# A change to a kernel

A Trainium2 kernel in raw Bass. Each change is traced through the code before it is run; then its result is given, and at the end why.

## The inputs

From the reference program:

~~~python
D_MODEL = 1024
BATCH = 1
SEQ = 512
DEPTH = 1
CHUNK = 64
N_META = 16
N_HEADS = 8
HEAD_DIM = 64
V_HEAD_DIM = 2 * HEAD_DIM
ATT_QK = N_HEADS * 2 * HEAD_DIM
ATT_V = N_HEADS * V_HEAD_DIM
CONV_CH = D_MODEL
CONV_K = 31
D_FF = 2816
FFN_CONV_K = 3
QB = 128
NEG_INF = -1e30
IN_COLS = 2 * ATT_QK + ATT_V + 2 * CONV_CH + 2 * D_MODEL
DEPTH_2 = 2
EXPAND = 2
D_MIX = EXPAND * D_MODEL
D_CONV = D_MIX // 2
D_RET = D_MIX - D_CONV
CONV_GROUPS = 8
CONV_K_2 = 3
RET_HEADS = 8
RET_HEAD_DIM = D_RET // RET_HEADS
CHUNK_2 = 128
ROPE_BASE = 10000.0
NORM_EPS = 1e-6
IN_COLS_2 = 4 * D_CONV + 4 * D_RET
_drawn_inputs = setup_inputs
def setup_inputs(seed=0):
    out = dict(first_inputs(seed))
    for name, value in second_inputs(seed + 1).items():
        if name != "x":
            out[name + "_2"] = value
    return out
def setup_inputs(seed=0):
    import zlib
    import numpy as np
    out = dict(_drawn_inputs(seed))
    spreads = {}
    factors = {'conv_ln_b': 3.718}
    for name, (base, spread) in spreads.items():
        noise = np.random.default_rng([zlib.crc32(name.encode()), seed]).standard_normal(out[name].shape)
        drawn = base * np.exp(spread * noise) if base else spread * noise
        out[name] = __import__('jax').numpy.asarray(drawn.astype(out[name].dtype))
    for name, factor in factors.items():
        out[name] = (out[name] * factor).astype(out[name].dtype)
    return out
~~~

## The kernel

This version passes the check below. Parts that the changes do not touch are left out, as marked.

~~~python
import concourse.bass as bass
from concourse import mybir
from contextlib import ExitStack
class Count:
    def __init__(self, sem):
        self.sem, self.n = sem, 0
    def up(self, by):
        self.n += by
        return (self, self.n)
def flat(tokens):
    for t in tokens:
        if isinstance(t, list):
# ... lines 13 to 18 left out
    def put(self, after, emit, mark=True):
# ... lines 20 to 28 left out
        for after, emit, sem, by in self.ops:
# ... lines 30 to 41 left out
):
# ... lines 43 to 57 left out
    NFF = 22
# ... lines 59 to 62 left out
    with ctx:
# ... lines 64 to 160 left out
        def mm(after, o, w, m, start, stop_, mark=False):
            return pe.put(after, lambda e: e.matmul(o, w, m, start=start, stop=stop_), mark)
        def mm_on(after, o, w, m, start, stop_, mark=False):
            return pe.put(after, lambda e: e.matmul(o, w, m, start=start, stop=stop_, skip_group_check=True), mark)
        def tr(after, o, i, mark=False):
# ... lines 166 to 172 left out
        def ts(after, o, a, s1, op0, s2=None, op1=None):
# ... lines 174 to 182 left out
        def rsqrt_steps(after, o, v, a):
# ... lines 184 to 186 left out
            for _ in range(3):
# ... lines 188 to 194 left out
        def rsqrt(after, o, v, a):
            steps = rsqrt_steps(after, o, v, a)
            while True:
                try:
                    next(steps)
# ... lines 200 to 208 left out
        free = [[] for _ in range(8)]
# ... lines 210 to 238 left out
        GATES_BY_SEVEN, VALUES_BY_SEVEN = range(4, 11), (5, 7, 9)
        first_ffn = len(plan)
        for a, b in GROUPS:
            for j in range(a, b):
                unit(cols(w_up[0], 256 * j), BY_K if j == 0 else SEVEN if j in GATES_BY_SEVEN else BY_COL)
                unit(cols(w_up[0], FF + 256 * j), SEVEN if j in VALUES_BY_SEVEN else BY_COL)
# ... lines 245 to 247 left out
        turns = [[n != 1 or ss_ is not SEVEN for n in range(len(ss_))] for _, ss_ in plan]
# ... lines 249 to 283 left out
        before = [max((r for r in range(s) if place[r] == place[s]), default=None) for s in range(len(slots))]
# ... lines 285 to 329 left out
        def split_hi(s):
            u, box, _ = slots[s]
# ... lines 332 to 386 left out
        def tick(n):
            beat[0] += 1
            for f in posts.pop(beat[0], []):
# ... lines 390 to 394 left out
        def products(slot, ks, xh, xl, xtok, dst, after, first, last, base=0):
            hi, lo, t_w = slot
            token = None
            for n, k in enumerate(ks):
                for c, parts in enumerate(dst):
                    wh, wl = hi[:, base + n, 128 * c:128 * c + 128], lo[:, base + n, 128 * c:128 * c + 128]
                    for i, (w, m) in enumerate(((wh, xh), (wh, xl), (wl, xh))):
                        for j, (o, a, b) in enumerate(parts):
                            begins = first and n == 0 and i == 0
# ... lines 404 to 406 left out
                            if begins and j == 0:
# ... lines 408 to 412 left out
                            t = mm(wait, o, w, m[:, k, a:b], begins, ends, mark=end)
# ... lines 414 to 421 left out
        ring = [0, 3]
        def next_pair():
            p = ring[0] % ring[1]
            ring[0] += 1
# ... lines 426 to 439 left out
        def two_tiles(parts, xh, xl, xtok):
            zd, ks = parts
            after = [claim(*banks) for _, _, banks in zd]
            for i, k in enumerate(ks):
                t = list(products(take(), k, xh, xl, xtok, [d for _, d, _ in zd], after, i == 0, i == len(ks) - 1))
                done(t[1])
                loose_run(loose_step[0])
            return [(z, t[c], banks) for c, (z, _, banks) in enumerate(zd)]
# ... lines 448 to 455 left out
        def loose_run(n):
            for _ in range(min(n, len(loose))):
                loose.pop(0)()
        def seven(dst, banks, after, hook, direct, summed_, used, width=256):
# ... lines 460 to 510 left out
        def whole():
# ... lines 512 to 547 left out
            def warm(n):
                for _ in range(n):
# ... lines 550 to 603 left out
            def first_part(c, part, k):
                zd = pairs[2 * c:2 * c + 2]
                tok = [[xh[q][f] for q in range(part + 1)] for f in range(KT)]
                t = list(products(first_slot[c], [k], NHI, NLO, tok, [d[part:part + 1] for _, d, _ in zd],
                                  [claim(b[part]) if k == 0 else None for _, _, b in zd], k == 0, k == 7, base=k % 4))
# ... lines 609 to 766 left out
            def turn_values():
                h, t_vt = pending.pop(0)
# ... lines 769 to 893 left out
            ring[0] += 1
# ... lines 895 to 1056 left out
            ring[1] = 4
            vset([], nst[:, 0:1], 1.0)
            quarters = [(f, q) for f in range(1, KT) for q in range(4)]
            def attention_step(i):
# ... lines 1061 to 1092 left out
                for _ in range(EARLY[i] if i < len(EARLY) else QUARTERS[r] if i < 31 else len(quarters)):
                    if quarters:
                        conv_out_quarter(*quarters.pop(0))
# ... lines 1096 to 1101 left out
                if r == 2 and h >= 2:
                    for _ in norm[0]:
# ... lines 1104 to 1111 left out
            ring[0] = 0
            lead = {"zd": [pair_dst(TQ) for _ in range(2)]}
            def lead_out(*ks):
                for k in ks:
                    if k % 4 == 0:
                        lead["slot"] = take(0)
                    lead["t"] = list(products(lead["slot"], [k], MHI, MLO, mtok, [d for _, d, _ in lead["zd"]],
                                              [claim(*b) if k == 0 else None for _, _, b in lead["zd"]], k == 0, k == 7, base=k % 4))
# ... lines 1120 to 1138 left out
            for _ in norm[0]:
# ... lines 1140 to 1164 left out
            lead_out(6)
            for n, ((z0, d0, b0), (z1, d1, b1)) in enumerate([lead["zd"]] * 2):
                lead["t", n] = list(products(lead["slot"], [7], MHI, MLO, [None] * 7 + [last_tok[n]], [d0[n:n + 1], d1[n:n + 1]], [None] * 2, False, True, base=3))
            lead["t"] = [[lead["t", n][c] for n in range(2)] for c in range(2)]
            mtok[7] = last_tok
            done(lead["t"][1][1])
            split(len(ready))
            SQF = [at(f"sqf{i}", [128, TQ], F, o_v + 2080 * i) for i in range(2)]
            SUM = at("sum", [128, TQ], F, o_v + 4160)
            SUM2 = at("sum2", [128, TQ], F, o_v + 6240)
            DGF = at("dgf", [128, 5, 128], F, o_v + 8320)
            o_zr = o_t + 1024
            ZR = [at(f"zr{i}", [128, 516], F, o_zr + 2080 * i) for i in range(5)]
            Y = [at(f"y{i}", [128, T2], F, o_zr + 10400 + 2048 * i) for i in range(5)]
            SHI, SLO, SF = [[at(f"{n}{i}", [128, 4, 258], dt, o_c + 32768 + 8256 * i + o) for i in range(4)]
                            for n, dt, o in (("shi", R, 0), ("slo", R, 4128), ("sf", F, 4128))]
            SPAN = [slice(0, 258), slice(256, TQ)]
            ntok, sq_used, t_sum2 = [None] * KT, [None, None], [None]
            def add_square(f, src, after):
                n = src.shape[1]
                a = act([after, sq_used[f % 2]], SQF[f % 2][:, 0:n], src, ACT.Square)
                if f == 0:
                    sq_used[0] = t_sum2[0] = dv.put([a], lambda e: e.tensor_copy(SUM[:, 0:n], SQF[0][:, 0:n]))
                else:
                    sq_used[f % 2] = t_sum2[0] = tt([a, t_sum2[0]], SUM[:, 0:n], SUM[:, 0:n], SQF[f % 2][:, 0:n], ALU.add)
                return a
            for j in range(4):
                if j == 0:
                    zs = [(z, lead["t"][c], banks) for c, (z, _, banks) in enumerate(lead["zd"])]
                else:
                    zs = two_tiles(([pair_dst(TQ), pair_dst(TQ)], HALVES), MHI, MLO, mtok)
                for c, (z, t, banks) in enumerate(zs):
                    f = 2 * j + c
                    a = tt([t], H[:, f, Q0:T1], H[:, f, Q0:T1], z, ALU.add)
                    release(a, *banks)
                    w = cv[:, f, WFFN:WFFN + 1]
                    b = act([a, t_vec], NHI[:, f, 0:TQ], H[:, f, Q0:T1], ACT.Copy, scale=w)
                    d = stt([b], NLO[:, f, 0:TQ], H[:, f, Q0:T1], w, NHI[:, f, 0:TQ].bitcast(F), ALU.mult, ALU.subtract)
                    ntok[f] = [b, d]
                    add_square(f, H[:, f, Q0:T1], a)
            FAR = at("far", [128, 192], F, o_t)
            o_cs = o_t + 5120 + 8192 + 8192 + 4096 + 4096 + 4160
            COS, SIN = at("cos", [128, T2], F, o_cs), at("sin", [128, T2], F, o_cs + 2048)
            TB = [at(f"tb{i}", [128, T2], F, o_zr + 20640 + 2048 * i) for i in range(4)]
            TI = at("ti", [128, T2], I32, o_zr + 20640 + 2048 * 4)
            AHI = at("ahi", [128, 8, T2], R, o_c)
            ALO = at("alo", [128, 8, T2], R, o_c + 16384)
            AF = at("af", [128, 8, T2], F, o_c + 16384)
            c_pos = Count(sem("pos"))
            t_pos = sp.dma([ntok], TI, positions_2[0].unsqueeze(0).to_broadcast([128, T2]), c_pos)
            st = {}
            def ffn_stats():
                for t, n in enumerate(SIZES):
                    tk = mm([t_sum2[0]], P[0:n, t:t + 1], SUM[:, 128 * t:128 * t + n], ones[:, 0:1], True, True, mark=True)
                tz = vset([], nx[:, 0:5], 1.0)
                a = ts([tk, tz], nx[:, 0:4], P[:, 0:4], 1.0 / D, ALU.mult, EPS, ALU.add)
                b = ts([a], nx[0:2, 4:5], P[0:2, 4:5], 1.0 / D, ALU.mult, EPS, ALU.add)
                t = rsqrt([a, b], rcol[:, 0:5], nx[:, 0:5], na[:, 0:5])
                st["d"] = [ts([t], DGF[0:n, i, 0:n], ident[0:n, 0:n], rcol[0:n, i:i + 1], ALU.mult) for i, n in enumerate(SIZES)]
            def ffn_broadcast():
                places = [P[:, 0:128], P[:, 128:256], P[:, 1024:1152], P[:, 1152:1280], P[:, 770:772]]
                for i, n in enumerate(SIZES):
                    tk = mm([st["d"][i]], places[i], ones[0:n, :], DGF[0:n, i, 0:n], True, True, mark=True)
                a = act([tk], rbc[:, 0:256], P[:, 0:256], ACT.Copy)
                a = act([a], rbc[:, 256:512], P[:, 1024:1280], ACT.Copy)
                st["r"] = act([a], rbc[:, 512:514], P[:, 770:772], ACT.Copy)
            zr_used, y_used, t_gate = [None] * 5, [None] * 5, {}
            nth = [0]
            later = []
            scaled = [False]
            def next_y():
                n = nth[0] % 5
                nth[0] += 1
                return n
            def up_out(z, t, banks, j, atok, jl):
                n = next_y()
                if scaled[0]:
                    a = act([t, zr_used[n]], ZR[n][:, 0:TQ], z, ACT.Copy)
                else:
                    a = tt([t, st["r"], zr_used[n]], ZR[n][:, 0:TQ], z, rbc[:, 0:TQ], ALU.mult)
# ... lines 1245 to 1262 stand in the diff
                    c = stt([b], y, z(1), cf[:, 44 + j:45 + j], y, ALU.mult, ALU.add)
                    c = stt([c], y, z(2), cf[:, 88 + j:89 + j], y, ALU.mult, ALU.add)
                    zr_used[n] = up["c", j] = c
                def meet():
                    if j < NFF:
                        t_gate[j] = (n, act([up["c", j]], y, y, ACT.Silu))
                    else:
                        g, tg = t_gate[j - NFF]
                        a = tt([up["c", j], tg], AF[:, jl, :], Y[g], Y[n], ALU.mult)
                        y_used[n] = y_used[g] = a
                        up["f", j] = a
                def high():
                    if j >= NFF:
                        up["h", j] = act([up["f", j]], AHI[:, jl, :], AF[:, jl, :], ACT.Copy)
                def rest():
                    if j >= NFF:
                        d = tt([up["h", j]], ALO[:, jl, :], AF[:, jl, :], AHI[:, jl, :].bitcast(F), ALU.subtract)
                        atok[jl] = [up["h", j], d]
                if steps:
                    step()
                later.append([taps, meet, high, rest])
            up = {}
            def step():
                for stages in list(later):
                    stages.pop(0)()
                    if not stages:
                        later.remove(stages)
            t_tab = []
            PARTS = (6.28125, 0.0019378662109375, -2.562999725341797e-06, 3.958120942115784e-09, 1.0253376273028358e-11)
            tb = {}
            table_steps = []
            def chain(o, i, s1, op0, s2=None, op1=None):
                table_steps.append(lambda: tb.update(t=ts([tb["t"], t_cst], o, i, s1, op0, s2, op1)))
            def tables():
                table_steps.append(lambda: tb.update(t=dv.put([t_pos], lambda e: e.tensor_copy(TB[0], TI))))
                chain(TB[0], TB[0], cst[:, 0:1], ALU.mult)
                magic = 12582912.0
                chain(TB[1], TB[0], 0.15915494309189535, ALU.mult, magic, ALU.add)
                chain(TB[1], TB[1], -magic, ALU.add)
                for c in PARTS:
                    table_steps.append(lambda c=c: tb.update(t=stt([tb["t"]], TB[0], TB[1], -c, TB[0], ALU.mult, ALU.add)))
                chain(TB[0], TB[0], 3.1415925, ALU.min, -3.1415925, ALU.max)
                def sines():
                    t_tab.append(act([tb["t"]], SIN, TB[0], ACT.Sin, scale=cst[:, 1:2]))
                    tb["t"] = act([tb["t"]], TB[2], TB[0], ACT.Sin, scale=0.5)
                table_steps.append(sines)
                table_steps.append(lambda: None)
                table_steps.append(lambda: tb.update(t=stt([tb["t"]], TB[2], TB[2], -2.0, TB[2], ALU.mult, ALU.mult)))
                table_steps.append(lambda: t_tab.append(ts([tb["t"]], COS, TB[2], 1.0, ALU.add)))
            a = tt([t_vec], wfp, cv[:, :, WFIN], cv[:, :, PRE], ALU.mult)
            b = tt([t_vec], wf2, cv[:, :, WFIN], cv[:, :, WFIN], ALU.mult)
            t_w = [a, b]
            xtok = [None] * KT
            s_two = [None]
            def last_sum(f, after):
                a = act([after, sq_used[f % 2]], SQF[f % 2][:, 0:T2], H[:, f, NM:T1], ACT.Square)
                if f == 0:
                    t_sum2[0] = dv.put([a], lambda e: e.tensor_copy(SUM[:, 0:T2], SQF[0][:, 0:T2]))
                    s_two[0] = sq_used[0] = ts([a], SUM2[:, 0:T2], SQF[0][:, 0:T2], wf2[:, 0:1], ALU.mult)
                else:
                    t_sum2[0] = tt([a, t_sum2[0]], SUM[:, 0:T2], SUM[:, 0:T2], SQF[f % 2][:, 0:T2], ALU.add)
                    s_two[0] = sq_used[f % 2] = stt([a, s_two[0]], SUM2[:, 0:T2], SQF[f % 2][:, 0:T2], wf2[:, f:f + 1], SUM2[:, 0:T2],
                                                    ALU.mult, ALU.add)
            t_hsum = {}
            def down_out(f, z, t, banks):
                hx = H[:, f, NM:T1]
                t_hsum[f] = tt([t], hx, hx, z, ALU.add)
                release(t_hsum[f], *banks)
            def down_parts(f):
                hx, w = H[:, f, NM:T1], wfp[:, f:f + 1]
                b = act([t_hsum[f], t_w], NHI[:, f, 0:T2], hx, ACT.Copy, scale=w)
                d = stt([b], NLO[:, f, 0:T2], hx, w, NHI[:, f, 0:T2].bitcast(F), ALU.mult, ALU.subtract)
                xtok[f] = [b, d]
            stok = [None] * 4
            def scale_tokens_again(read):
                x = [[NF[:, 4 * r:4 * r + 4, SPAN[c]] for c in range(2)] for r in range(2)]
                tk = {}
                def scaled_(f):
                    tk["f", f] = stt([read, st["r"]], NF[:, f, 0:TQ], H[:, f, Q0:T1], cv[:, f, WFFN:WFFN + 1], rbc[:, 0:TQ], ALU.mult, ALU.mult)
                def sum_(i, a, b, op, after):
                    tk["s", i] = tt([read, after], SF[i], a, b, op)
                def high(f):
                    tk["h", f] = act([tk["f", f]], NHI[:, f, 0:TQ], NF[:, f, 0:TQ], ACT.Copy)
                def low(f):
                    d = tt([tk["h", f], [tk["s", i] for i in range(4)]], NLO[:, f, 0:TQ], NF[:, f, 0:TQ], NHI[:, f, 0:TQ].bitcast(F), ALU.subtract)
                    ntok[f] = [tk["h", f], d]
                def sum_high(i):
                    tk["sh", i] = act([tk["s", j] for j in range(4)], SHI[i], SF[i], ACT.Copy, scale=-1.0 if i == 0 else 1.0)
                def sum_low(i):
                    if i == 0:
                        d = stt([tk["sh", i]], SLO[i], SF[i], -1.0, SHI[i].bitcast(F), ALU.mult, ALU.subtract)
                    else:
                        d = tt([tk["sh", i]], SLO[i], SF[i], SHI[i].bitcast(F), ALU.subtract)
                    stok[i] = [tk["sh", i], d]
                first = [lambda f=f: scaled_(f) for f in range(KT)]
                first += [lambda: sum_(1, x[0][0], x[0][1], ALU.subtract, [tk["f", f] for f in range(4)]),
                          lambda: sum_(2, x[1][1], x[0][1], ALU.subtract, [tk["f", f] for f in range(8)]),
                          lambda: sum_(0, SF[1], x[1][1], ALU.add, tk["s", 1]),
                          lambda: sum_(3, SF[0], x[1][0], ALU.subtract, tk["s", 0])]
                first += [lambda: high(0), lambda: high(1)]
                for f in range(KT):
                    first += [lambda f=f: low(f)] + ([lambda f=f: high(f + 2)] if f + 2 < KT else [])
                rest = [lambda: sum_high(1), lambda: sum_high(2)]
                for i, j in ((1, 0), (2, 3), (0, None), (3, None)):
                    rest += [lambda i=i: sum_low(i)] + ([lambda j=j: sum_high(j)] if j is not None else [])
                return first + rest
            for g, (ja, jb) in enumerate(GROUPS):
                atok = [None] * 8
                ring[1] = 2 if g else 4
                far[0] = 3 if g else 2
                for j in range(ja, jb):
                    if j == 0:
# ... lines 1375 to 1387 stand in the diff
                            ffn_broadcast()
                            for n in range(2):
                                up_out(*zs[n], n, atok, n)
                        up_out(*v, NFF + 2 * j + c, atok, 2 * (j - ja) + c)
                loose_run(len(loose))
                fill(taken[0] + 3)
                read = (pe.count, pe.count.n)
                while later:
                    step()
                if g == len(GROUPS) - 1:
                    t_far = sp.dma([zr_used, y_used, read], FAR, decay, Count(sem("far")))
                between = scale_tokens_again(read) if g == 0 else table_steps
# ... lines 1400 to 1406 stand in the diff
                        zd[j] = [bank_dst(2 * p), bank_dst(2 * p + 1)], claim(2 * p), claim(2 * p + 1)
                    t = list(products(take(), range(n * i, n * i + n), AHI, ALO, atok, [d for _, d, _ in zd[j][0]], zd[j][1:], i == 0, i == 1))
                    done(t[1])
                    for _ in range(min(4 if i == 0 and j < 2 else 6, len(between))):
                        between.pop(0)()
                    last = g == len(GROUPS) - 1
                    loose_run(4 if last else 2)
                    if i == 1:
                        loose.extend([lambda f=2 * j + c, z=z, t=t[c], banks=banks: down_out(f, z, t, banks)
                                      for c, (z, _, banks) in enumerate(zd[j][0])])
                        if last:
                            loose.extend([lambda f=2 * j + c: down_parts(f) for c in range(2)])
                            loose.extend([lambda f=2 * j + c: last_sum(f, t_hsum[f]) for c in range(2)])
                if g < len(GROUPS) - 1:
                    fill(taken[0] + 3)
                    loose_run(len(loose))
                assert not between
                scaled[0] = True
            loose_run(len(loose))
            MXH = at("mxh", [128, 16, T2], R, o_c)
            THI = [at(f"thi{i}", [128, 4, 256], R, o_c + 8192 * i) for i in range(4)]
            TLO = [at(f"tlo{i}", [128, 4, 256], R, o_c + 8192 * i + 4096) for i in range(4)]
            TF = [at(f"tf{i}", [128, 4, 256], F, o_c + 8192 * i + 4096) for i in range(4)]
            XW = [at(f"xw{i}", [128, 4, 256], F, o_c + 32768 + 8192 + 4096 * i) for i in range(2)]
            MXL = at("mxl", [128, 16, T2], R, o_c + 32768)
            MXF = at("mxf", [128, 16, T2], F, o_c + 32768)
            off = [o_t]
            def temp(name, shape, dt=F, size=None):
                a = off[0]
                n = 4
                for q in shape[1:]:
                    n *= q
                off[0] += size or n
                return at(name, shape, dt, a)
            OSC, VSC = [at(n, [128, 4, NH], F, o_t + 768 + 128 * i) for i, n in enumerate(("osc", "vsc"))]
            off[0] += 1024
            SW = [temp(f"sw{i}", [128, T2]) for i in range(2)]
            KTK = at("ktk", [128, 3, 128], F, off[0] - 4096)
            STATE = at("state", [128, 3, 128], F, off[0] - 4096 + 1536)
            QR = [temp(f"qr{i}", [128, T2]) for i in range(2)]
            KR = [temp(f"kr{i}", [128, T2]) for i in range(2)]
            VTK = temp("vtk", [128, 4, 256])
            ZT = [at(f"zt{i}", [128, T2], F, off[0] + 2048 * i) for i in range(2)]
            SZ = temp("sz", [128, 4, 256])
            OX = at("ox", [128, KT, T2], F, o_t + 5120)
            SD = temp("sd", [128, 4, 128])
            off[0] += 2048
            XA = [temp(f"xa{i}", [128, T2]) for i in range(2)]
            DG2 = at("dg2", [128, 8, 128], F, off[0] - 4096)
            PA = [temp(f"pa{i}", [128, TQ], size=2080) for i in range(2)]
            assert off[0] == o_cs
            R2 = at("r2", [128, T2], F, o_cs + 4096)
            RB = rbc[:, 0:T2]
            OUT = at("outs", [128, 4, D], F, o_nlo)
            PBC = at("pbc", [128, D], F, o_nhi)
            c_pbc = Count(sem("pbc"))
            c_out = [Count(sem(f"out{i}")) for i in range(5)]
            RC = ast.rearrange("p a b -> p (a b)")
            JK = ones_d
            CAUSAL = FAR[:, 0:128].unsqueeze(1).to_broadcast([128, 4, 128])
            GROW, FALL = [FAR[:, c:c + 32].rearrange("p (t h) -> p t h", h=NH) for c in (128, 160)]
            t_x = list(t_hsum.values())
            sd_used = []
            def columns(after, src, bank, c0):
                for t in range(4):
                    tk = mm([after] + claim(bank), P[:, 512 * bank + c0 + t:512 * bank + c0 + t + 1],
                            src[:, 128 * t:128 * t + 128], ones[:, 0:1], True, True, mark=True)
                return tk
            def diagonals(after, r, base):
                return [ts([after], DG2[:, base + t, :], ident, r[:, t:t + 1], ALU.mult) for t in range(4)]
            def spread(toks, base, bank):
                for t in range(4):
                    tk = mm([toks[t]] + claim(bank), P[:, 512 * bank + 128 * t:512 * bank + 128 * t + 128], ones, DG2[:, base + t, :], True, True, mark=True)
                return tk
            def layer(l):
                def stats():
                    zc = 3584 + (256 if l else 0)
                    k1 = columns([t_sum2[0]], SUM3 if l else SUM, 7, zc - 3584)
                    k2 = columns([s_two[0]], SUM2, 7, 4) if l == 0 else None
                    t = ts([k1, k2], nx[:, 0:4], P[:, zc:zc + 4], 1.0 / D, ALU.mult, EPS, ALU.add)
# ... lines 1487 to 1529 left out
                def token_sums():
# ... lines 1531 to 1533 left out
                    def scaled(i):
# ... lines 1535 to 1559 left out
                    steps = [lambda: scaled(0), lambda: scaled(1), negative] + [lambda n=n: first(n) for n in range(4)] + [third, second] + \
                        [lambda n=n: fourth(n) for n in range(4)]
                    steps.append(lambda: parts(1))
                    for i, j in ((1, 2), (2, 0), (0, 3)):
                        steps += [lambda j=j: parts(j), lambda i=i: lows(i)]
                    return steps + [lambda: lows(3)]
# ... lines 1566 to 1580 left out
                for p in range(4):
# ... lines 1582 to 1591 left out
                    for name, dst, bb in (("q", QR, b1), ("k", KR, b2)):
                        if p:
                            def hook(m):
                                tick(2)
                                if m == 1 and carried:
                                    carried.pop()()
# ... lines 1598 to 1763 left out
                    if (l, p) == (1, 0):
                        later_by = {0: 2, 3: 2, 6: 2, 13: 2, 15: 2, 17: 2, 20: 2}
                        carried.append(pieces.pop(27))
# ... lines 1767 to 1802 left out
                    for n, kind in enumerate("xcbz"):
# ... lines 1804 to 1819 left out
                        if (l, p, n) == (1, 0, 0):
                            zd = [bank_dst(b) for b in sets[0][:2]]
                            for k in range(KT):
# ... lines 1823 to 1826 left out
                                t = list(products(slot, [k], NHI, NLO, xtok, [d for _, d, _ in zd],
                                                  [claim(*b) for _, _, b in zd], k == 0, k == 7, base=k % 4))
# ... lines 1829 to 1833 left out
                            for c, (z, _, b) in enumerate(zd):
# ... lines 1835 to 1838 left out
                        steps = [x_out, c_out, b_out, z_out]["xcbz".index(kind)]
                        for pair in zip(*[steps(c, t[c], fs[c]) for c in range(2)]):
# ... lines 1841 to 1860 left out
            def mix_out(mtok, mix_high, mix_low, after):
                extra_free.extend(after)
                for j, banks in enumerate(([4, 5], [0, 1], [2, 3])):
                    if j == 0:
# ... lines 1865 to 1868 left out
                        for i, n in enumerate((0, 2, 3, 1)):
# ... lines 1870 to 1872 left out
                            for k in range(4 * n, 4 * n + 4):
                                t = list(products(slot, [k], MXH, MXL, mtok, [d for _, d, _ in zs], [claim(b) for b in banks],
# ... lines 1875 to 1878 left out
                        zs = [(z, t[c], b) for c, (z, _, b) in enumerate(zs)]
# ... lines 1880 to 1888 left out
                held = [take() for _ in range(4)]
# ... lines 1890 to 1953 left out
                for _ in scales(0, 4):
# ... lines 1955 to 1978 left out
            def halves_qk():
                means, scales, rows, renew = [between[n] for n in ("means", "scales", "rows", "renew")]
                held = [take(0) for _ in range(3)]
# ... lines 1982 to 1988 left out
                for n in range(2):
                    if n == 0:
# ... lines 1991 to 1993 left out
                        steps = scales(1, 6)
                        next(steps)
                        held.append(take(0))
                        next(steps)
                        for f in range(7, 10):
                            renew(0, f, steps)
                            next(steps, None)
# ... lines 2001 to 2041 left out
            def last_out(mtok, mix_split):
# ... lines 2043 to 2052 left out
                for k in range(13):
                    for _ in range(4):
# ... lines 2055 to 2061 left out
                last = [take() for _ in range(3)]
# ... lines 2063 to 2091 left out
        def _(eng):
            pe.play(eng)
        @block.vector
        def _(eng):
            dv.play(eng)
        @block.scalar
        def _(eng):
            ac.play(eng)
        @block.gpsimd
        def _(eng):
            po.play(eng)
        @block.sync
        def _(eng):
# ... lines 2105 to 2146 left out
~~~

## The check

Each version is built for the chip and then run in the instruction-level simulator with its race detector on. The run must end, and the outputs must be finite and agree with the reference within bounds. A version can fail by a data race, a semaphore race, a deadlock, NaN or inf, wrong values, a read of memory that it has not written, or a refusal by the build. The simulator fills memory that was never written with NaN and refuses most reads of bytes that still belong to an earlier tile.

## Change 1, to the kernel above

~~~diff
--- before.py
+++ after.py
@@ -1245,18 +1245,28 @@
                 release(a, *banks)
                 up_taps(n, a, j, atok, jl, Y[n], lambda i: ZR[n][:, i:i + T2])
                 loose_run(2 if scaled[0] else 1)
-            def up_seven(j, atok, jl, banks):
+            begins = []
+            def begin(n=2):
+                for _ in range(min(n, len(begins))):
+                    begins.pop(0)()
+            def up_seven(j, atok, jl, banks, carry):
                 ns = [next_y(), next_y()]
+                begins_due = bool(begins)
                 def hook(m):
                     tick(1)
-                    if m in (2, 5):
+                    if m in (1, 5):
+                        begin(1)
+                    if m in ((3, 6) if begins_due else (2, 5)):
                         step()
                 t = seven([ZR[n] for n in ns], banks, [zr_used[n] for n in ns], hook,
                           lambda r, c: (NHI[:, 4 * r:4 * r + 4, SPAN[c]], NLO[:, 4 * r:4 * r + 4, SPAN[c]], ntok[4 * r:4 * r + 4]),
                           lambda i: (SHI[i], SLO[i], [stok[i]] * 4), [None] * 4, width=258)
                 for c, n in enumerate(ns):
                     z = ZR[n].rearrange("p (h t) -> p h t", h=2)
-                    up_taps(n, t[c], j + c, atok, jl + c, Y[n].rearrange("p (h t) -> p h t", h=2), lambda i, z=z: z[:, :, i:i + 256], False)
+                    begins.append(lambda c=c, n=n, z=z: up_taps(n, t[c], j + c, atok, jl + c, Y[n].rearrange("p (h t) -> p h t", h=2),
+                                                                lambda i: z[:, :, i:i + 256], False))
+                if not carry:
+                    begin()
             def up_taps(n, ready_, j, atok, jl, y, z, steps=True):
                 b = act([ready_, t_vec, y_used[n]], y, z(0), ACT.Identity, bias=cf[:, 132 + j:133 + j], scale=cf[:, j:j + 1])
                 def taps():
@@ -1375,13 +1385,13 @@
                         zs = two_tiles(([pair_dst(TQ), pair_dst(TQ)], HALVES), NHI, NLO, ntok)
                         ffn_stats()
                     elif j in GATES_BY_SEVEN:
-                        up_seven(2 * j, atok, 2 * (j - ja), [6, 7, 4])
+                        up_seven(2 * j, atok, 2 * (j - ja), [6, 7, 4], j in VALUES_BY_SEVEN)
                     else:
                         for c in range(2):
                             z = tile(TQ, NHI, NLO, ntok)
                             up_out(*z, 2 * j + c, atok, 2 * (j - ja) + c)
                     if j in VALUES_BY_SEVEN:
-                        up_seven(NFF + 2 * j, atok, 2 * (j - ja), [5, 2, 3])
+                        up_seven(NFF + 2 * j, atok, 2 * (j - ja), [5, 2, 3], j + 1 < jb)
                     for c in range(2) if j not in VALUES_BY_SEVEN else ():
                         v = tile(TQ, NHI, NLO, ntok)
                         if j == 0 and c == 0:
@@ -1400,7 +1410,8 @@
                 if g == 1:
                     tables()
                 n, ring[1], far[0] = jb - ja, 4, 2
-                zd, t_part = {}, {}
+                ring[0] += (2 - ring[0]) % 4
+                zd = {}
                 for j, i in DOWN:
                     if i == 0:
                         p = next_pair()
~~~

### Trace

1. The diff, in order.
- `up_seven` gains a `carry` argument and a `begins` list. The `up_taps` calls (the ACT write of `Y[n]` from `ZR[n]`) become queued lambdas, popped by hook at m = 1 and m = 5. When the list was non-empty on entry, `step()` moves from m = 2, 5 to m = 3, 6. `if not carry: begin()` flushes.
- The gate call passes `j in VALUES_BY_SEVEN`; banks 6, 7, 4 unchanged.
- The value call passes `j + 1 < jb`; banks 5, 2, 3 unchanged.
- `ring[0] += (2 - ring[0]) % 4` picks the first PSUM pair for the down products, and `t_part` goes.

2. Do the queued lambdas keep the right values? `c`, `n`, `z` are bound as defaults; `t`, `j`, `jl` and `atok` are locals or parameters of that one `up_seven` call. `y_used[n]` is read inside `up_taps`, so at pop time. No late-binding fault.

3. Are any begins lost at a group's end? A value call with j + 1 = jb has carry False and flushes its own pair. A carried pair is popped one at m = 1 and one at m = 5 of the next `up_seven`. If j is in VALUES_BY_SEVEN and j + 1 < jb, then j + 1 is in GATES_BY_SEVEN (4 to 10), so another `up_seven` does follow. `while later: step()` then finds every entry. This closes.

4. Slots. `next_y` runs modulo 5, and each j takes four numbers: two gates, then two values. Thus j = 4 takes numbers 16 to 19 (slots 1, 2, 3, 4), j = 5 takes 20 to 23 (slots 0, 1, 2, 3), and j = 6 takes 24 to 27 (slots 4, 0, 1, 2). Each entry in `later` has stages taps, meet, high, rest. A gate's silu result stays in Y[g] until the matching value's meet reads `Y[g]` and sets `y_used[n] = y_used[g] = a`.

5. j = 4: the gate call finds no begins and carry is False, so 16 and 17 begin at once. The values come from `tile` and `up_out`, each calling `step()`. By the end, 16 and 17 have met, 18 has done taps, and 19 is just queued. GROUPS itself is left out; carry True at j = 5 needs jb above 6.

6. j = 5 gate call: no begins due, so steps fall at m = 2 (18 meet, 19 taps) and m = 5 (19 meet). Number 18's meet sets `y_used[1]`, 19's sets `y_used[2]`. Numbers 20 and 21 are queued as begins, since carry is True.

7. j = 5 value call, ns = slots 2 and 3. m = 1: 20 begins on Y[0]. m = 3: 20 taps. m = 5: 21 begins on Y[1], after 18's meet through `y_used[1]`. m = 6: 20 meet (silu into Y[0]) and 21 taps. `zr_used` for slots 0 and 1 is therefore set. Numbers 22 and 23 stay queued if carry is True.

8. j = 6 gate call, ns = slots 4 and 0. `zr_used[4]` comes from 19 and `zr_used[0]` from 20; both are current. m = 1: 22 begins on Y[2]. m = 3: 21 meet (silu into Y[1]) and 22 taps. m = 5: 23 begins on Y[3]. m = 6: 22 meet, which sets `y_used[0]` and `y_used[2]`, and 23 taps. Number 23 has not met. In the earlier code both values met at m = 5 here, so the new one is a stage behind. Then `begin()` runs for 24 (Y[4], guarded by 19's meet) and 25 (Y[0], guarded by 22's meet). Both are covered.

9. j = 6 is not in VALUES_BY_SEVEN, so its values go through `tile` and `up_out`. `next_y()` gives 26 % 5 = slot 1. ZR[1] is safe: `zr_used[1]` is 21's taps. Is Y[1] free? It holds the silu of gate 21, which value 23 still has to multiply.

10. `up_taps` runs `b = act([ready_, t_vec, y_used[n]], y, z(0), ACT.Identity, ...)` first, and only afterwards `if steps: step()`. At that point `y_used[1]` is still the token of 18's meet, from step 6. The act overwriting Y[1] is thus emitted without a wait on 23's meet. The `step()` after it emits that meet: `tt([up["c", j], tg], AF[:, jl, :], Y[g], Y[n], ALU.mult)` with g = 1.

11. Could another wait order the two? The act waits on the ZR copy, which waits on PE's token and `zr_used`. All these tokens precede the emission of 23's meet, so none can contain it. The meet waits on `up["c", 23]` (VectorE) and `tg`, the silu of 21, which precedes the act on ScalarE. No path runs either way. The Trainium skill's overview says that engines run in parallel and synchronize only through semaphores, so the VectorE read and the ScalarE write of Y[1] are unordered.

12. Could an unseen `step()` come before the act? The body of `tile` and the loop in `seven` are left out. The printed `loose` entries are `down_out`, `down_parts` and `last_sum`, with no step among them. `up_out` prints `release(a, *banks)` directly before `up_taps`. A hook called once for each of seven products gives m = 0 to 6; if m = 6 were not called, the lag would only be longer.

13. The remaining hunk: with `ring[1] = 4`, adding (2 - ring[0]) % 4 makes the first pair 2, banks 4 and 5. `claim(2 * p)` and `claim(2 * p + 1)` still take each bank's release tokens, so the choice only changes waiting. No printed line uses `t_part`.

14. Weighing: the lambdas, the ZR reuse and the bank order close. Y[1] at the first tile value after a carried value pair (j = 6 if its group continues) does not: the write is emitted before its last reader and lacks that reader's token. In time the multiply would probably run first, as the act must await a whole tile of matmuls, so the numbers might even agree. The race detector should still report the ScalarE write against the VectorE read in SBUF. The forecast is a data race; the doubt rests on the unseen GROUPS, `seven` and `tile`.

Verdict before the run: it fails with a data race (chance of passing: 12 in 100).

### Result

The version failed with a data race.

~~~text
RaceCondition: Single-core race (core 0)
WRITE(y1_135) without proper synchronization with prior op READ(y1_135) which is DVE instruction #988, but this WRITE is only synchronized with DVE instructions through #981.
Prior Instruction I-16466 : DVE TensorTensor out=[dt.float32@af_161_set+1536:[[4096, 128], [1, 512]]] in=[dt.float32@y1_135_set:[[512, 128], [1, 512]], dt.float32@y3_137_set:[[512, 128], [1, 512]]] op=AluOpType.mult  update:S[dve]++1
Current Instruction I-20436 : ACT Activation wait:S[act]>=591 out=[dt.float32@y1_135_set:[[512, 128], [1, 512]]] in=[dt.float32@zr1_130_set:[[516, 128], [1, 512]], dt.float32@cf_67_set+166:[[177, 128], [1, 1]], dt.float32@cf_67_set+34:[[177, 128], [1, 1]], 0] func=ActivationFunctionType.Identity  update:S[act]++1
~~~

## Trying a fix

Steps 8 to 10 found it. DVE #988 is value 23's meet: y1 is Y[g], y3 its Y[n], af+1536 is jl = 3. The ACT Identity is number 26's, ordered only through DVE #981. The meet must be emitted before that act reads y_used[1].

~~~diff
--- before.py
+++ after.py
@@ -1267,4 +1267,6 @@
                                                                 lambda i: z[:, :, i:i + 256], False))
                 if not carry:
+                    if begins_due:
+                        step()
                     begin()
             def up_taps(n, ready_, j, atok, jl, y, z, steps=True):
~~~

After m = 6 the added step emits 23's meet, so y_used[1] holds its token when 26 begins. It also covers Y[2] at j = 10, where value 39's meet lagged likewise. Gates stay ahead of values in later, and every stage finds its inputs emitted. The extra step in a flushing value call only advances stages. Remaining doubt: the bodies of seven and tile, and a fault in the bank order hidden until now. Chance of passing: 87 in 100.

The patched version passed the check.

The run confirms that one `step()` ahead of the flush orders the act behind the multiply, and it showed no bank fault; no chip was used. The patch is a cure that leaves the carry in place. If the group ends with j = 7, the same call also fires in the flushing value call there, and 29's silu is emitted ahead of 30's and 31's begins, which this fault did not need. This and the j = 10 claim rest on the left-out GROUPS, and no run tested either alone.

## Why change 1 failed

A write into a reused buffer has to wait for that buffer's last reader, and the code keeps this rule by hand in `y_used`, read when the act is emitted. Before the change both values of j = 5 met at m = 5 of the next `up_seven`, ahead of the first tile value's act. The Trainium skill's overview says engines synchronize only through semaphores, so a chip has the hazard too; wrong numbers there: not run.

The trace in hindsight. The trace's forecast was right, and its cause is the reported one. Steps 8 to 10 decide it and hold. One false detail is in step 11: "waits on `up["c", 23]`". The dictionary is keyed by j, and running number 23 has j = 22 + 2·5 + 1 = 33, so the key is `up["c", 33]`. The result settles the doubt about GROUPS in steps 5 and 14 for this group: jl = 3 for j = 5 gives ja = 4, and had that group ended at j = 5, `while later: step()` would have emitted the multiply before the act, so the carry was on. Steps 7, 8 and 12 leaned on the left-out bodies of `seven`, `tile` and part of `loose`; the pair reported and the pass of the patched version fit them.

To carry over. When a change delays pipeline stages that record a buffer's last reader, check at each later reuse of that slot that the reader's token is stored before the overwriting instruction is emitted, and not by a call after it, or that another wait orders the two.
